# A change to a kernel

A Trainium2 kernel in Tile for eight cores. Each change is traced through the code before it is run; then its result is given, and at the end why.

## The inputs

From the reference program:

~~~python
D_MODEL = 1024
BATCH = 1
SEQ = 1024
DEPTH = 2
GRID_W = 64
N_MEM = 256
EPS = 1e-6
POOL_WIDTH = D_MODEL // 2
POOL_GROUPS = 4
POOL_GROUP_W = POOL_WIDTH // POOL_GROUPS
POOL_WINDOWS = (2, 4, 8, 16)
MLA_HEADS = 8
MLA_NOPE = 64
MLA_ROPE = 32
MLA_V = 64
MLA_QK = MLA_NOPE + MLA_ROPE
Q_LORA = D_MODEL // 4
KV_LORA = D_MODEL // 8
ROPE_THETA = 10000.0
Q_BLOCK = 128
W_IN_EVEN = POOL_WIDTH + Q_LORA + KV_LORA + MLA_ROPE
MIX_EVEN = POOL_WIDTH + MLA_HEADS * MLA_V
NA_HEADS = 16
NA_HEAD_DIM = 64
NA_KH = 8
NA_KW = 16
NA_WIDTH = NA_HEADS * NA_HEAD_DIM
MEM_HEADS = 4
MEM_HEAD_DIM = D_MODEL // MEM_HEADS
D_FF = 4 * D_MODEL
kernel_name = "hybrid_pool_mla_natten_encoder"
~~~

The reference program's inputs, by name, type and shape, before any split over the cores:

~~~text
x: bfloat16 [1, 1024, 1024]
mem: bfloat16 [1, 256, 1024]
mix_norm_g: bfloat16 [2, 1024]
xattn_norm_g: bfloat16 [2, 1024]
ff_norm_g: bfloat16 [2, 1024]
w_mem_q: bfloat16 [2, 1024, 1024]
mem_q_g: bfloat16 [2, 256]
w_mem_o: bfloat16 [2, 1024, 1024]
w_ff1: bfloat16 [2, 1024, 4096]
w_ff2: bfloat16 [2, 4096, 1024]
mem_tok_norm_g: bfloat16 [1024]
w_mem_kv: bfloat16 [1024, 2048]
mem_k_g: bfloat16 [256]
w_in_e: bfloat16 [1, 1024, 928]
pool_w: bfloat16 [1, 4, 128, 128]
pool_scale: bfloat16 [1, 512]
q_lora_g: bfloat16 [1, 256]
w_uq: bfloat16 [1, 256, 768]
kv_lora_g: bfloat16 [1, 128]
w_ukv: bfloat16 [1, 128, 1024]
mla_q_g: bfloat16 [1, 96]
mla_k_g: bfloat16 [1, 96]
w_out_e: bfloat16 [1, 1024, 1024]
w_qkv_o: bfloat16 [1, 1024, 3072]
na_q_g: bfloat16 [1, 64]
na_k_g: bfloat16 [1, 64]
na_rpb: bfloat16 [1, 16, 15, 31]
w_out_o: bfloat16 [1, 1024, 1024]
~~~

## The kernel

This version passes the check below. Parts that the changes do not touch are left out, as marked.

~~~python
import numpy as np
import concourse.bass as bass
from concourse import mybir
F32 = mybir.dt.float32
F16 = mybir.dt.float16
BF = mybir.dt.bfloat16
AF = mybir.ActivationFunctionType
OP = mybir.AluOpType
AX = mybir.AxisListType
EPS = 1e-6
GROUPS = [list(range(8))]
def input_shard_spec():
# ... lines 13 to 45 left out
def kernel(tc, ins, outs):
    nc = tc.nc
    V, S, P_, T = nc.vector, nc.scalar, nc.gpsimd, nc.tensor
# ... lines 49 to 52 left out
    msk_d = nc.inline_tensor(mask.astype(bfn))
# ... lines 54 to 56 left out
    RB, RA = 7, 5
    with tc.sbuf_pool(name="s", bufs=1) as sp, \
# ... lines 59 to 61 left out
        def sb(shape, dt, name, tag=None, bufs=1):
            return sp.tile(shape, dt, name=name, tag=tag or name, bufs=bufs)
        rot = {"big": [0, 2], "tp": [4, 5], "sm": [6, 7], "f1": [0, 1, 6, 7], "ab": [0, 1], "cd": [2, 3], "b3": [0, 2, 4], "b6": [6], "b7": [7], "b4": [4], "b5": [5], "k0": [0], "k2": [2], "k3": [3], "hp": [2, 3, 4, 5], "k1": [1]}
        cnt = {}
        def bank(kind, shape, dt, name):
            n = cnt.get(kind, 0)
            cnt[kind] = n + 1
            b = rot[kind][n % len(rot[kind])]
            return pp.tile(shape, dt, name=f"{name}_{kind}{n}", offset=b * 2048)
        def big(name):
            return bank("big", [128, 1024], F32, name)
        def sm(name, kind="sm"):
            return bank(kind, [128, 512], F32, name)
        def tp(name):
            return bank("tp", [128, 8, 128], F16, name)
        dma = nc.sync.dma_start
# ... lines 78 to 81 left out
        def ring(src, name, n=4, gate=None, act=False):
# ... lines 83 to 107 left out
        dma(out=xhb[0:8, :], in_=ins["x"][0, bass.ds((pid * 128 + 1016) % 1024, 8), :])
        dma(out=xhb[8:16, :], in_=ins["x"][0, bass.ds((pid * 128 + 128) % 1024, 8), :])
        ident = sb([128, 2, 128], F16, "ident")
        V.tensor_copy(out=ident[:], in_=identb[:])
        idb = identb[:, 0, :]
        idn = ident[:, 0, :]
# ... lines 114 to 126 left out
        sdma(out=grow[0:16, :], in_=ins["xattn_norm_g"][:].rearrange("l (k p) -> (l k) p", p=128))
        sdma(out=grow[16:32, :], in_=ins["ff_norm_g"][:].rearrange("l (k p) -> (l k) p", p=128))
        sdma(out=grow[32:40, :], in_=ins["mix_norm_g"][1].rearrange("(k p) -> k p", p=128))
        sdma(out=grow[40:48, :], in_=ins["mem_tok_norm_g"][:].rearrange("(k p) -> k p", p=128))
        sdma(out=grow[51:55, :], in_=ins["pool_scale"][0].rearrange("(g p) -> g p", p=128))
        wu = wp.tile([128, 4096], BF, name="wu", tag="ring", bufs=RB)
        wuq = wu[:, 0:1536].rearrange("p (k n) -> p k n", k=2)
        wukv = wu[:, 1536:2560]
        dma(out=wukv, in_=ins["w_ukv"][0])
        dma(out=wuq, in_=ins["w_uq"][0].rearrange("(k p) n -> p k n", p=128))
        wmkv = ring(ins["w_mem_kv"], "wmkv", 2)
        gq = bgain(ins["mla_q_g"][0], 96, "gq")
        gk = bgain(ins["mla_k_g"][0], 96, "gk")
        tabr = load([128, 32], F32, tab_d[bass.ds(pid * 128, 128), 0:32], "tabr")
        wina = ring(ins["w_in_e"][0, :, 0:512], "win_a")
        memb = sb([128, 2, 1024], BF, "memb", tag="at0")
        dma(out=memb[:], in_=ins["mem"][0].rearrange("(t p) d -> p t d", p=128))
        padd = dp.tile([32 * 128], BF, name="padd")
        dma(out=padd[:].rearrange("(p f) -> p f", p=32), in_=pad[:])
        tab = load([128, 640], F32, tab_d[bass.ds(pid * 128, 128), :], "tab")
        Traw = sb([128, 2, 960], BF, "Tb1")
        for a in range(2):
            for h in range(2):
                src = padd[:]
                src = bass.AP(src.tensor, src.offset + h * 2048 + (1 - a) * 128, [[1, 64], [128, 15], [1, 64]])
                dma(out=Traw[a * 64:(a + 1) * 64, h].rearrange("p (e c) -> p e c", e=15), in_=src)
        grow2 = sb([8, 128], BF, "grow2")
        sdma(out=grow2[0:2, :], in_=ins["mem_k_g"][:].rearrange("(g p) -> g p", p=128))
        sdma(out=grow2[2:6, :], in_=ins["mem_q_g"][:].rearrange("l (k p) -> (l k) p", p=128))
        for q_, nm in ((6, "na_q_g"), (7, "na_k_g")):
            for h in range(2):
                sdma(out=grow2[q_:q_ + 1, h * 64:(h + 1) * 64], in_=ins[nm][0:1, :])
        epst = sb([128, 1], F32, "epst")
        V.memset(epst[:], EPS)
        ones = sb([128, 128], BF, "ones")
        V.memset(ones[:], 1.0)
        id32 = sb([128, 128], F32, "id32")
        P_.tensor_copy(out=id32[:], in_=idn)
        blk = sb([128, 128], BF, "blk")
        P_.memset(blk[:], 0.0)
        P_.memset(blk[0:64, 0:64], 1.0)
        P_.memset(blk[64:128, 64:128], 1.0)
        c128 = sb([128, 128], BF, "c128")
        P_.memset(c128[:], 1.0 / 128)
        def cols(rows, n, name, kind):
            ps = bank(kind, [128, 8, 128], BF, name + "p")
# ... lines 173 to 176 left out
        def lnexp(out, in_, scale, bias, pw=-0.5):
            S.activation(out=out, in_=in_, func=AF.Ln, scale=scale, bias=bias)
            S.activation(out=out, in_=out, func=AF.Exp, scale=pw)
        def sumsq(src, name, rows=128):
            n = src.shape[-1]
            q = sb([rows, 1], F32, name + "q", tag="ssq", bufs=4)
            j = sb([128, 1024], F16, name + "j", tag="junk")
            S.activation(out=j[:rows, :n], in_=src, func=AF.Square, accum_out=q[:])
            return q
        def transp(src, n, dst, eng=None):
            rows = src.shape[0]
            ps = tp("tps")
            for k in range(n):
                T.transpose(ps[:, k, :rows], src[:, k * 128:(k + 1) * 128], idn[:rows, :rows])
            if eng is V:
                V.tensor_copy(out=dst, in_=ps[:, :n, :rows])
            else:
                S.copy(out=dst, in_=ps[:, :n, :rows])
# ... lines 195 to 199 left out
        def exchange(dst, src, pat="R p S f -> S p R f", repeat=False, mid=None):
            with tc.collective(replica_groups=GROUPS, shared_outs=[dst], sems=1) as cc:
                (rs,) = cc.sems
                kw = {"repeat": pat} if repeat else {"rearrange": pat}
                inc = cc.remote_dma_broadcast_einops(dst, src, remote_sem=rs, **kw)
                if mid is not None:
                    mid()
                cc.wait_inc(rs, inc, acquire=[dst])
        def slot(shape, dt, name):
            t = wp.tile([128, 4096], BF, name=name, tag="act", bufs=RA)
# ... lines 210 to 218 left out
        class Half:
            def __init__(self, tiles):
                self.t = tiles
            def __getitem__(self, k):
                return self.t[k // 4][:, k % 4, :]
        def proj(banks, w, rhs, halves=(0, 1)):
            for kh in halves:
                for i, ps in enumerate(banks):
                    for t in range(4):
                        for k in range(4 * kh, 4 * kh + 4):
                            T.matmul(ps[:, t * 128:(t + 1) * 128], lhsT=w(k, 4 * i + t), rhs=rhs[k], start=k == 0 and t == 0, stop=k == 7 and t == 3)
        def wsl(ws):
            return lambda k, n: ws[n // 4][:, k, (n % 4) * 128:(n % 4 + 1) * 128]
        def boundary(ys, g0_, gnext=None, fs=None):
            g = G8[:, g0_:g0_ + 8] if fs is None else Gf[:]
            hT = [sb([128, 4, 128], F16, f"hb{i}", tag=f"hi{i}") for i in range(2)]
            sq = [sb([128, 4, 128], BF, f"sqx{i}", tag=("po", "qr")[i]) for i in range(2)]
            for i in range(2):
                y3 = ys[i][:].rearrange("p (t n) -> p t n", t=4)
                for d in range(4):
                    V.scalar_tensor_tensor(out=hT[i][:, d, :], in0=y3[:, d, :], scalar=g[:, 4 * i + d:4 * i + d + 1], in1=xg[i][:, d, :], op0=OP.mult, op1=OP.add)
            for i in range(2):
                y3 = ys[i][:].rearrange("p (t n) -> p t n", t=4)
# ... lines 242 to 248 left out
            return Half(hT), Half(sq)
        def xattn_w(l, gate=None):
            return ([ring(ins["w_mem_q"][l, :, n * 512:(n + 1) * 512], f"wq{l}{n}", gate=gate) for n in range(2)],
                    [ring(ins["w_mem_o"][l, :, n * 512:(n + 1) * 512], f"wo{l}{n}", gate=gate) for n in range(2)])
        def pre(gcols):
            for i in range(2):
                P_.tensor_tensor(out=xg[i][:], in0=xT[i][:], in1=gcols[:, 4 * i:4 * i + 4].unsqueeze(2).to_broadcast([128, 4, 128]), op=OP.mult)
        def ends(ap):
            return ap.rearrange("p k (a b) -> p k a b", b=8)[:, :, 0:18:17, :]
        def ff_w1(l, ns, gates=(), mid=None):
            w = {}
            for i, n in enumerate(ns):
                w[n] = ring(ins["w_ff1"][l, :, n * 512:(n + 1) * 512], f"w1{l}{n}", act=n < 5, gate=gates[i] if i < len(gates) else None)
                if i == 2 and mid is not None:
                    mid()
            return w
        hi = [sb([128, 4, 144], F16, f"hi{i}") for i in range(2)]
        lo = [sb([128, 4, 144], F16, f"lo{i}") for i in range(2)]
        sqx0 = sb([128, 8, 144], BF, "sqx0", tag="U")
# ... lines 268 to 273 left out
        g0c = cols(grow0, 8, "g0c", "b6")
        for _ in range(3):
            T.matmul(wps[:], lhsT=warm[:, 0:128], rhs=warm[:], start=True, stop=True)
        xps = [bank(("b4", "b5")[i], [128, 4, 128], BF, f"xps{i}") for i in range(2)]
        for k in range(8):
            T.transpose(xps[k // 4][:, k % 4, :], xb[:, k * 128:(k + 1) * 128], idb)
        for _ in range(3):
            T.matmul(wps[:], lhsT=warm[:, 0:128], rhs=warm[:], start=True, stop=True)
        V.tensor_tensor(out=hi[0][:, :, own], in0=xps[0][:], in1=g0c[:, 0:4].unsqueeze(2).to_broadcast([128, 4, 128]), op=OP.mult)
        for k in range(4):
            S.mul(out=hi[1][:, k, own], in_=xps[1][:, k, :], mul=g0c[:, 4 + k:5 + k])
# ... lines 285 to 288 left out
        for i in range(2):
            S.copy(out=xT[i][:], in_=xps[i][:])
        cps0, cps1 = sm("cps0", "b6"), sm("cps1", "b7")
        krp = sm("krp", "k3")
# ... lines 293 to 305 left out
        xhps = bank("k1", [128, 8, 128], BF, "xhps")
# ... lines 307 to 309 left out
        Gk = cols(grow, 55, "G", "k2")
# ... lines 311 to 314 left out
        V.tensor_tensor(out=xhg[:], in0=xhps[:, :, 0:16], in1=g0c[:].unsqueeze(2).to_broadcast([128, 8, 16]), op=OP.mult)
        S.activation(out=ends(sqx0[:]), in_=xhps[:, :, 0:16].rearrange("p k (a b) -> p k a b", b=8), func=AF.Square)
# ... lines 317 to 321 left out
        csq = sb([128, 3, 128], BF, "csq")
        for t in range(3):
            ps, o, _ = cslot[t]
            S.mul(out=cT[0][t][:], in_=ps[:, o:o + 128], mul=Gk[:, 48 + t:49 + t])
        for t in range(3):
            ps, o, _ = cslot[t]
            V.scalar_tensor_tensor(out=cT[1][t][:], in0=ps[:, o:o + 128], scalar=Gk[:, 48 + t:49 + t], in1=cT[0][t][:], op0=OP.mult, op1=OP.subtract)
        S.activation(out=csq[:, 0, :], in_=cps0[:, 0:128], func=AF.Square)
        S.activation(out=csq[:, 1:3, :].rearrange("p a b -> p (a b)"), in_=cps1[:, 0:256], func=AF.Square)
        kr = sb([128, 32], F32, "kr")
        V.tensor_copy(out=kr[:], in_=krp[:, 0:32])
        pq, pk = slot([128, 8, 192], F16, "pq"), slot([128, 8, 256], F16, "pk")
        rq_, rk = slot([128, 8, 192], F16, "rq"), slot([128, 8, 256], F16, "rk")
        wm = slot([128, 2, 8, 256], BF, "wm")
        P_.tensor_tensor(out=wm[:, 0], in0=wmkv[:], in1=Gk[:, 40:48].unsqueeze(2).to_broadcast([128, 8, 256]), op=OP.mult)
# ... lines 337 to 339 left out
        kp = big("kps")
# ... lines 341 to 343 left out
        stx = bank("b4", [128, 512], F32, "stx")
        for k in range(8):
            T.matmul(stx[:, 0:1], lhsT=sqx0[:, k, own], rhs=ones[:, 0:1], start=k == 0, stop=k == 7)
        stp = bank("b5", [128, 512], F32, "stp")
# ... lines 348 to 356 left out
        for g2 in range(2):
            up = sm("ups", ("b6", "b7")[g2])
# ... lines 359 to 365 left out
            ups.append(up)
        X, eX, Ck, C, eCk, eC, cX, scX, vsc = [c1(n) for n in ("X", "eX", "Ck", "C", "eCk", "eC", "cX", "scX", "vsc")]
# ... lines 368 to 370 left out
        k3 = kp[:].rearrange("p (h d) -> p h d", h=8)
        sk = sb([128, 8, 96], F32, "skk", tag="sqt", bufs=2)
        S.activation(out=sk[:, :, 0:64], in_=k3[:, :, 0:64], func=AF.Square)
# ... lines 374 to 376 left out
        V.tensor_tensor(out=gqs[:, 0:64], in0=gqs[:, 0:64], in1=gk[:, 0:64], op=OP.mult)
        ts(X[:], stx[:, 0:1], 1.0 / 1024, EPS)
        ts(eX[:], X[:], EPS, None)
        V.reciprocal(out=cX[:], in_=X[:])
# ... lines 381 to 383 left out
        V.tensor_tensor(out=cX[:], in0=cX[:], in1=Ck[:], op=OP.mult)
        ks = c1("ks", 8)
        V.tensor_reduce(out=ks[:], in_=sk[:, :, 0:64], axis=AX.X, op=OP.add)
        V.tensor_tensor(out=krq[:], in0=krq[:], in1=cX[:], op=OP.mult)
# ... lines 388 to 394 left out
        V.tensor_tensor(out=qr0[:], in0=q3[:, :, 64:96], in1=gqs[:, 64:96].unsqueeze(1).to_broadcast([128, 8, 32]), op=OP.mult)
        qn = sb([128, 8, 64], F32, "qn")
        V.tensor_tensor(out=qn[:], in0=q3[:, :, 0:64], in1=gqs[:, 0:64].unsqueeze(1).to_broadcast([128, 8, 64]), op=OP.mult)
        S.copy(out=pq[:, :, 0:64], in_=qn[:])
        def rope(E, dst, src, nh, t):
            cb = tabr[:, 0:16].unsqueeze(1).to_broadcast([128, nh, 16])
            sn = tabr[:, 16:32].unsqueeze(1).to_broadcast([128, nh, 16])
# ... lines 402 to 409 left out
        rope(P_, qr[:], qr0[:], 8, sb([128, 4, 8, 16], F32, "qropet"))
        P_.tensor_copy(out=pq[:, :, 64:96], in_=qr[:])
        P_.tensor_tensor(out=pq[:, :, 160:192], in0=qr[:], in1=pq[:, :, 64:96], op=OP.subtract)
        kn = sb([128, 8, 64], F32, "kn")
        V.tensor_tensor(out=kn[:], in0=k3[:, :, 0:64], in1=rkh[:].unsqueeze(2).to_broadcast([128, 8, 64]), op=OP.mult)
        S.copy(out=pk[:, :, 0:64], in_=kn[:])
        S.mul(out=pk[:, :, 192:256], in_=k3[:, :, 64:128], mul=vsc[:])
        krg = sb([128, 1, 32], F32, "krg")
        V.scalar_tensor_tensor(out=krg[:, 0, :], in0=kr[:], scalar=scX[:], in1=gk[:, 64:96], op0=OP.mult, op1=OP.mult)
# ... lines 419 to 421 left out
        V.tensor_tensor(out=krh[:], in0=krr[:].to_broadcast([128, 8, 32]), in1=rkh[:].unsqueeze(2).to_broadcast([128, 8, 32]), op=OP.mult)
        V.tensor_tensor(out=pq[:, :, 96:160], in0=qn[:], in1=pq[:, :, 0:64], op=OP.subtract)
        V.tensor_copy(out=pk[:, :, 64:96], in_=krh[:])
        V.tensor_tensor(out=pk[:, :, 96:160], in0=kn[:], in1=pk[:, :, 0:64], op=OP.subtract)
        V.tensor_tensor(out=pk[:, :, 160:192], in0=krh[:], in1=pk[:, :, 64:96], op=OP.subtract)
        sq = sb([128, 8, 96], F32, "sqq", tag="sqt", bufs=2)
        S.activation(out=sq[:], in_=q3, func=AF.Square)
        memT = sb([128, 8, 256], BF, "memT", tag="at1")
        for t in range(2):
            mps = bank(("b4", "b5")[t], [128, 8, 128], BF, "mtp")
            for k in range(8):
                T.transpose(mps[:, k, :], memb[:, t, k * 128:(k + 1) * 128], idb)
            if t == 0:
                S.copy(out=memT[:, :, 0:128], in_=mps[:])
        qs = c1("qs", 8)
        V.tensor_reduce(out=qs[:], in_=sq[:], axis=AX.X, op=OP.add)
        V.tensor_copy(out=memT[:, :, 128:256], in_=mps[:])
        rqh = c1("rqh", 8)
        lnexp(rqh[:], qs[:], 1.0 / 96, eC[:])
        with tc.collective(replica_groups=GROUPS, shared_outs=[rq_[:], rk[:], rqa[:]], sems=3) as cc:
            for sem_, dst, src in zip(cc.sems, (rq_, rk, rqa), (pq[:], pk[:], rqh[:].unsqueeze(2))):
                cc.remote_dma_broadcast_einops(dst[:], src, remote_sem=sem_, rearrange="R p S f -> S p R f")
            wpool = sb([128, 4, 128], BF, "wpool")
            dma(out=wpool[:], in_=ins["pool_w"][0].rearrange("g c d -> c g d"))
            woute = [ring(ins["w_out_e"][0, :, n * 512:(n + 1) * 512], f"woute{n}", gate=rqh[:, 0:2]) for n in range(2)]
            xw0 = [[ring(ins["w_mem_q"][0, :, n * 512:(n + 1) * 512], f"wq0{n}", gate=rqh[:, 0:2]) for n in range(2)], []]
# ... lines 448 to 457 left out
        po = sb([128, 8, 64], F16, "po")
        ro = sb([128, 8, 64], F16, "ro")
        khi = hd[2][:96].rearrange("p a b -> p (a b)")
        klo = hd[3][:96].rearrange("p a b -> p (a b)")
        mk = [sb([128, 512], F16, f"mk{i}") for i in range(2)]
        mall = [slot([128, 8, 512], F16, f"mall{i}") for i in range(2)]
        G8 = sb([128, 48], F32, "G8")
        Gf = sb([128, 8], F32, "Gf")
        gmq = [c1(f"gmq{l}", 2) for l in range(2)]
        kmT = [[sb([128, 2, 2, 256], F16, f"kmT{i}{h}") for h in range(2)] for i in range(2)]
        vm = sb([128, 4, 512], F16, "vm")
        st_ = {}
        def scores(t):
            ps = bank("b3", [128, 1024], F32, "sps")
            for lh, rh, st, sp__ in ((hd[0], khi, True, False), (hd[1], khi, False, False), (hd[0], klo, False, True)):
                for n0 in (0, 512):
                    T.matmul(ps[:, n0:n0 + 512], lhsT=lh[:96, t, :], rhs=rh[:, n0:n0 + 512], start=st, stop=sp__)
            st_[t] = ps
        def soft(t):
            ps = st_[t]
            rq = rqa[:, t, :]
            mx = sb([128, 1], F32, "amx", bufs=4)
            V.tensor_reduce(out=mx[:], in_=ps[:], axis=AX.X, op=OP.max, negate=True)
            ts(mx[:], mx[:], rq, None)
            p = sb([128, 1024], F16, "ap", tag="p16", bufs=3)
# ... lines 483 to 500 stand in the diff
        mX, me, rr, rv = [sb([128, 2], F32, n) for n in ("mX", "me", "rr_", "rv")]
        mss, msk2 = sb([128, 2], F32, "mss"), sb([128, 2], F32, "mss2")
        mraw = sb([128, 2, 256], F32, "mraw", tag="qn")
        def sqacc(src, acc, name):
            j = sb([128, 1024], F16, name + "j", tag="junk")
            S.activation(out=j[:, :src.shape[-1]], in_=src, func=AF.Square, accum_out=acc)
        def mem_s(t):
            sqacc(memb[:, t, :], mss[:, t:t + 1], f"mm{t}")
        mp = bank("b3", [128, 1024], F32, "mps")
        def mem_m(pi):
# ... lines 511 to 513 left out
        def mem_c():
            S.copy(out=mraw[:], in_=mp[:].rearrange("p (t n) -> p t n", t=2)[:, :, 0:256])
            ts(mX[:], mss[:], 1.0 / 1024, EPS)
            ts(me[:], mX[:], EPS, None)
        def mem_r():
            for t in range(2):
                sqacc(mraw[:, t, :], msk2[:, t:t + 1], f"mk{t}")
            for t in range(2):
                S.activation(out=rr[:, t:t + 1], in_=msk2[:, t:t + 1], func=AF.Ln, scale=1.0 / 256, bias=me[:, t:t + 1])
            S.activation(out=rr[:], in_=rr[:], func=AF.Exp, scale=-0.5)
            lnexp(rv[:], mX[:], 1.0, 0.0)
        def mem_k():
            ts(rr[:], rr[:], tab[:, 560:561], None)
            V.scalar_tensor_tensor(out=rr[:], in0=rv[:], scalar=tab[:, 561:562], in1=rr[:], op0=OP.mult, op1=OP.add)
            for t in range(2):
                S.mul(out=mk[0][:, t * 256:(t + 1) * 256], in_=mraw[:, t, :], mul=rr[:, t:t + 1])
        def mem_l():
            for t in range(2):
                V.scalar_tensor_tensor(out=mk[1][:, t * 256:(t + 1) * 256], in0=mraw[:, t, :], scalar=rr[:, t:t + 1], in1=mk[0][:, t * 256:(t + 1) * 256], op0=OP.mult, op1=OP.subtract)
        def mem_x():
            with tc.collective(replica_groups=GROUPS, shared_outs=[mall[0][:], mall[1][:]], sems=2) as cc:
# ... lines 535 to 540 stand in the diff
            Gm = cols(grow2, 8, "Gm", "k2")
            ts(G8[:], Gk[:, 0:48], 0.125, None)
            ts(Gf[:], Gk[:, 32:40], 8.0, None)
            for l in range(2):
# ... lines 545 to 565 stand in the diff
            apb.append(ap_)
            for g in range(4):
                T.matmul(ap_[:, g * 128:(g + 1) * 128], lhsT=wpool[:, g, :], rhs=d16[:, g, :], start=True, stop=True)
        def pool_a():
            for g in range(4):
                S.mul(out=aT[:, g, :], in_=apb[0][:, g * 128:(g + 1) * 128], mul=Gk[:, 51 + g:52 + g])
        def heads(i):
            ps = bank("hp", [128, 8, 128], F16, "hps")
            for s_ in range(8):
                T.transpose(ps[:96, s_, :], (rq_, rk)[i // 2][:, s_, (i % 2) * 96:(i % 2 + 1) * 96], idn)
            if i % 2:
                S.copy(out=hd[i][:96], in_=ps[:96])
# ... lines 578 to 588 left out
        V.tensor_tensor(out=R144[:, 0:8], in0=R144[:, 0:8], in1=tab[:, 544:552], op=OP.mult)
        V.tensor_tensor(out=R144[:, 136:144], in0=R144[:, 136:144], in1=tab[:, 552:560], op=OP.mult)
        U = sb([128, 4, 144], F32, "U")
        for g2 in range(2):
            V.tensor_tensor(out=U[:, 2 * g2:2 * g2 + 2, :], in0=ups[g2][:, 0:288].rearrange("p (g n) -> p g n", g=2), in1=R144[:].unsqueeze(1).to_broadcast([128, 2, 144]), op=OP.mult)
        P_.tensor_tensor(out=s1[:, :, 0:143], in0=U[:, :, 0:143], in1=U[:, :, 1:144], op=OP.add)
        P_.tensor_tensor(out=s2[:, 1:4, 0:141], in0=s1[:, 1:4, 0:141], in1=s1[:, 1:4, 2:143], op=OP.add)
        P_.tensor_tensor(out=s3[:, :, 0:137], in0=s2[:, 2:4, 0:137], in1=s2[:, 2:4, 4:141], op=OP.add)
        P_.tensor_tensor(out=s4[:, 0:129], in0=s3[:, 1, 0:129], in1=s3[:, 1, 8:137], op=OP.add)
        srcs = [s1[:, 0, 7:135], s2[:, 1, 6:134], s3[:, 0, 4:132], s4[:, 0:128]]
        for g in range(4):
            P_.tensor_tensor(out=dpl[:, g], in0=srcs[g], in1=tab[:, 32 + g * 128:160 + g * 128], op=OP.mult)
        P_.tensor_tensor(out=d16[:], in0=dpl[:], in1=U[:, :, 8:136], op=OP.subtract)
# ... lines 602 to 637 stand in the diff
        oTm = sb([128, 4, 128], F16, "oTm", tag="oT0")
        ys0 = [sm(f"y{n}", "ab") for n in range(2)]
        cat = Half([aT, oTm])
        proj(ys0, wsl(woute), cat, (0,))
        wps = sm("kwro", "b4")
        for _ in range(6):
            T.matmul(wps[:], lhsT=idn, rhs=aT[:].rearrange("p a b -> p (a b)"), start=True, stop=True)
        transp(ro[:].rearrange("p a b -> p (a b)"), 4, oTm[:], eng=V)
        proj(ys0, wsl(woute), cat, (1,))
        hT, sq = boundary(ys0, 0, gnext=16)
        Tb = [sb([128, 2, 960], BF, "Tb0"), Traw]
        for h in range(2):
            P_.tensor_tensor(out=Tb[0][:, h].rearrange("p (e c) -> p e c", e=15), in0=Traw[:, h].rearrange("p (e c) -> p e c", e=15), in1=cmk[:, 0:64].unsqueeze(1).to_broadcast([128, 15, 64]), op=OP.add)
            P_.tensor_tensor(out=Tb[1][:, h].rearrange("p (e c) -> p e c", e=15), in0=Tb[0][:, h].rearrange("p (e c) -> p e c", e=15), in1=cmk[:, 64:79].unsqueeze(2).to_broadcast([128, 15, 64]), op=OP.add)
        front.__exit__(None, None, None)
        def colsum(sq, kind):
            ps = sm("cs", kind)
# ... lines 655 to 657 left out
        def rowsum(sq, kind):
            ps = sm("rs", kind)
# ... lines 660 to 662 left out
        def keep_warm(n, rhs, kind="cd"):
            ps = sm("kw", kind)
            for _ in range(n):
                T.matmul(ps[:], lhsT=idn, rhs=rhs, start=True, stop=True)
        def xattn(l, hT, sq, ws):
            wq, wo = ws
            kms = (kmT[0], kmT[1]) if l == 0 else (kmT[0],)
            qps = [sm(f"xq{n}", "cd") for n in range(2)]
            w1_ = lambda k, n: wq[1][:, k, n * 128:(n + 1) * 128]
            proj(qps[:1], wsl(wq), hT)
            proj(qps[1:], w1_, hT, (0,))
            cps = colsum(sq, "tp")
            proj(qps[1:], w1_, hT, (1,))
            eb = sb([128, 1], F32, "eb")
            qT = [sb([128, 4, 128], F16, f"xqT{i}", tag=("lo0", "lo1")[i]) for i in range(2)]
# ... lines 678 to 695 stand in the diff
                for hl in range(2):
# ... lines 697 to 752 stand in the diff
                xt = [sm(f"xtok{i}", "cd") for i in range(2)]
                xtok = sb([128, 1024], F32, "xtok", tag="at1")
            R = sb([128, 128], F32, "R")
            aa = [None] * 8
            for j, n in enumerate(w1):
                ps = sm("f1", "f1")
                proj([ps], lambda k, t: w1[n][:, k, t * 128:(t + 1) * 128], hT)
                if j == 0:
                    rps = rowsum(sq, "tp")
                    lnexp(R[:], rps[:, 0:128], 1.0 / 1024, epst[:])
                if j == 1 and final is not None:
# ... lines 764 to 767 left out
                a1 = sb([128, 4, 128], F16, "a1", bufs=2)
                V.scalar_tensor_tensor(out=a1[:], in0=ps[:].rearrange("p (t n) -> p t n", t=4), scalar=0.0, in1=R[:].unsqueeze(1).to_broadcast([128, 4, 128]), op0=OP.max, op1=OP.mult)
                a = sb([128, 4, 128], F16, f"aa{n}", tag=("s1", "s2", "U", "s3", "d16", "ro", "qr0", "krh")[n])
                S.activation(out=a[:], in_=a1[:], func=AF.Square)
                aa[n] = a
            if final is None:
                ys = [sm(f"fy{n}", "cd") for n in range(2)]
                for n in range(8):
                    w2 = ring(ins["w_ff2"][l, n * 512:(n + 1) * 512, :], f"w2{l}{n}", act=n >= 4)
                    for i in range(2):
                        for d in range(4):
                            for f in range(4):
                                T.matmul(ys[i][:, d * 128:(d + 1) * 128], lhsT=w2[:, f, (4 * i + d) * 128:(4 * i + d + 1) * 128], rhs=aa[n][:, f, :], start=n == 0 and f == 0 and d == 0, stop=n == 7 and f == 3 and d == 3)
                return ys
            w2 = [[ring(ins["w_ff2"][l, m * 1024:(m + 1) * 1024, n * 512:(n + 1) * 512], f"w2{l}{n}{m}", act=4 * n + m < 5) for m in range(4)] for n in range(2)]
            for n, c0, c1 in ((0, 0, 256), (0, 256, 512), (1, 512, 768), (1, 768, 896), (1, 896, 1024)):
                yp = sm("fo", "cd")
                for f in range(32):
                    T.matmul(yp[:, :c1 - c0], lhsT=aa[f // 4][:, f % 4, :], rhs=w2[n][f // 8][:, f % 8, c0 - n * 512:c1 - n * 512], start=f == 0, stop=f == 31)
                xo = sb([128, c1 - c0], BF, f"xout{c0}", tag={0: "mk0", 256: "oT0", 512: "mk1", 768: "po", 896: "oT1"}[c0])
                V.scalar_tensor_tensor(out=xo[:], in0=yp[:, :c1 - c0], scalar=64.0, in1=xtok[:, c0:c1], op0=OP.mult, op1=OP.add)
                final(xo, c0, c1)
        with tc.manual_schedule(engines={E_.PE, E_.DVE, E_.Activation}):
            ys = xattn(0, hT, sq, xw0)
            hT, sq = boundary(ys, 16, gnext=32)
        ys = ff(0, hT, sq, w1_0)
        wqkv_t = wp.tile([128, 4096], BF, name="wqkv", tag="ring", bufs=RB)
        wqkv = wqkv_t[:, :3072].rearrange("p (k s n) -> p k s n", k=8, s=3)
        for s_ in range(3):
            dma(out=wqkv[:, :, s_, :], in_=ins["w_qkv_o"][0, :, bass.ds(pid * 128 + s_ * 1024, 128)].rearrange("(k p) n -> p k n", p=128))
        hsz = (1, 1, 2, 2, 2)
        hall = [sb([128, 8, 128], F16, f"hall{j}", tag=f"at{j}") for j in range(2)] + [slot([128, 8, 256], F16, f"hall{j}") for j in range(2, 5)]
# ... lines 800 to 806 left out
        no = sb([128, 8, 128], F16, "no", tag="xb")
        hq = [sb([128, n, 128], F16, f"hq{j}", tag=("hi0", "hi1", "lo0", "lo1", "p16")[j], bufs=3 if j == 4 else 1) for j, n in enumerate(hsz)]
        hk = [(j, i) for j, n in enumerate(hsz) for i in range(n)]
        sqx = [sb([128, 4, 128], BF, f"sqx{i}", tag=("po", "qr")[i]) for i in range(2)]
        Ed = [sb([128, 4, 128], BF, f"Ed{i}", tag=f"mk{i}") for i in range(2)]
        nat = tc.manual_schedule(engines={E_.PE, E_.DVE, E_.Activation})
        nat.__enter__()
        V.scalar_tensor_tensor(out=gn[:], in0=Gm[:, 6:7], scalar=0.125, in1=Gm[:, 7:8], op0=OP.mult, op1=OP.mult)
        y3 = [y[:].rearrange("p (t n) -> p t n", t=4) for y in ys]
# ... lines 816 to 820 left out
        kwp = sm("kwq", "b4")
        for _ in range(10):
            T.matmul(kwp[:, :128], lhsT=idn, rhs=hq[0][:, 0, :], start=True, stop=True)
        for _ in range(8):
            T.matmul(kwp[:, :256], lhsT=idn, rhs=hq[2][:].rearrange("p a b -> p (a b)"), start=True, stop=True)
        qkps = [[sm(f"qk{s_}{t}", f"k{2 * s_ + t}") for t in range(2)] for s_ in range(2)]
        vps = [sm(f"vps{t}", f"b{6 + t}") for t in range(2)]
        def qk_mm(j, t):
            for s_ in range(2):
                for k, (jj, kk) in enumerate(hk):
                    if jj == j:
                        T.matmul(qkps[s_][t][:], lhsT=wqkv[:, k, s_, :], rhs=hall[j][:, 4 * t:4 * t + 4, kk * 128:(kk + 1) * 128], start=k == 0, stop=k == 7)
        with tc.collective(replica_groups=GROUPS, shared_outs=[h_[:] for h_ in hall] + [Xall[:]], sems=6) as cc:
            dsts = hall + [Xall]
# ... lines 835 to 842 left out
            wait(1)
            for j, t in ((0, 0), (0, 1), (1, 0), (1, 1)):
                qk_mm(j, t)
            cs = sm("cs1", "b6")
            sqh = Half(sqx)
            for k in range(8):
                T.matmul(cs[:, 0:1], lhsT=sqh[k], rhs=ones[:, 0:1], start=k == 0, stop=k == 7)
            V.tensor_copy(out=X1[:], in_=cs[:, 0:1])
            send(5)
            for j in range(2, 6):
                wait(j)
# ... lines 854 to 860 stand in the diff
                    T.matmul(vps[t][:, b * 128:(b + 1) * 128], lhsT=hall[j][:, 4 * t + b, kk * 128:(kk + 1) * 128], rhs=wqkv[:, k, 2, :], start=k == 0 and b == 0, stop=k == 7 and b == 3)
        def qk_sq(s_, t):
            q2 = sb([128, 512], BF, f"nsq{s_}{t}", tag=("ro", "krh", "oT0", "oT1")[2 * s_ + t])
            S.activation(out=q2[:], in_=qkps[s_][t][:], func=AF.Square)
            return q2
        def qk_ss(q2, t, n):
            ss = sm("nss", "tp")
            T.matmul(ss[:], lhsT=blk[:], rhs=q2[:], start=True, stop=False)
            T.matmul(ss[:], lhsT=ones[:], rhs=Ed[t][:].rearrange("p a b -> p (a b)"), start=False, stop=True)
            rr_ = sb([128, 512], F32, "nrr", tag=f"hd{n % 2 + 2}")
            lnexp(rr_[:], ss[:], 1.0 / 64, 0.0)
# ... lines 872 to 884 left out
        for t in range(2):
            V.tensor_tensor(out=Ed[t][:], in0=idb.unsqueeze(1).to_broadcast([128, 4, 128]), in1=Xe[:, 4 * t:4 * t + 4].unsqueeze(2).to_broadcast([128, 4, 128]), op=OP.mult)
# ... lines 887 to 897 left out
        def v_out(t):
            V.tensor_tensor(out=rv1[:, 4 * t:4 * t + 4, :], in0=vps[t][:].rearrange("p (t n) -> p t n", t=4), in1=rt[:, 4 * t:4 * t + 4].unsqueeze(2).to_broadcast([128, 4, 128]), op=OP.mult)
        un = {}
        def nscores(u):
# ... lines 902 to 911 left out
            ps = bank("b3", [128, nk], F32, "nsp")
# ... lines 913 to 918 left out
        def nsoft(u):
# ... lines 920 to 922 left out
            mx = sb([128, 1], F32, "nmx", bufs=4)
            V.tensor_reduce(out=mx[:], in_=ps[:, :nk], axis=AX.X, op=OP.max, negate=True)
            p = sb([128, 640], F16, f"np{u % 4}", tag=("sqt", "hd2", "qropet", "junk")[u % 4], bufs=2 if u % 4 == 0 else 1)
            rl = sb([128, 1], F32, "nrl", bufs=4)
            S.activation(out=p[:, :nk], in_=ps[:, :nk], func=AF.Exp, bias=mx[:], accum_out=rl[:])
            un[c, h] = (p, nk // 128, s0, rl)
        def nptrans(u):
            c, h = u // 2, u % 2
            p, nb, s0, rl = un[c, h]
            tps = bank("sm" if u < 14 else "b3", [128, 512], F32, "ntp")
            tv = tps[:].bitcast(F16)
            for b in range(nb):
                T.transpose(tv[:, b * 128:(b + 1) * 128], p[:, b * 128:(b + 1) * 128], idn)
            un[c, h] = (tps, nb, s0, rl)
        def ncopy(u, eng=None):
            c, h = u // 2, u % 2
            tps, nb, s0, rl = un[c, h]
            pT = sb([128, 8, 128], F16, "pT", bufs=3)
            (S.copy if h and eng is None else V.tensor_copy)(out=pT[:, 0:nb].rearrange("p a b -> p (a b)"), in_=tps[:].bitcast(F16)[:, 0:nb * 128])
            un[c, h] = (pT, tps, nb, s0, rl)
        def npv(u):
            c, h = u // 2, u % 2
            pT, tps, nb, s0, rl = un[c, h]
            o = tps[:, 384:448]
            for b in range(nb):
                T.matmul(o, lhsT=pT[:, b, :], rhs=rv1[:, s0 + b, h * 64:(h + 1) * 64], start=b == 0, stop=b == nb - 1)
        def nrecip(u):
            V.reciprocal(out=un[u // 2, u % 2][3][:], in_=un[u // 2, u % 2][3][:])
        def nnorm(u):
            c, h = u // 2, u % 2
            pT, tps, nb, s0, rl = un[c, h]
            if h:
                V.tensor_scalar(out=no[:, c, h * 64:(h + 1) * 64], in0=tps[:, 384:448], scalar1=rl[:], scalar2=None, op0=OP.mult)
            else:
                S.mul(out=no[:, c, h * 64:(h + 1) * 64], in_=tps[:, 384:448], mul=rl[:])
# ... lines 958 to 980 left out
            if u >= 5 and u % 2:
                nnorm(u - 4)
            if u >= 3 and u % 2:
                ncopy(u - 3)
        for u in (14, 15):
            nrecip(u)
            nptrans(u)
            ncopy(u, V)
        for u in (13, 14, 15):
            npv(u)
# ... lines 991 to 997 stand in the diff
            transp(nro[:, 4 * i:4 * i + 4, :].rearrange("p a b -> p (a b)"), 4, oT[i][:], eng=(V, S)[i])
        ys = [sm(f"ny{n}", "ab") for n in range(2)]
        proj(ys, wsl(wouto), Half(oT))
        hT, sq = boundary(ys, 8, gnext=24)
        with tc.manual_schedule(engines={E_.PE, E_.DVE, E_.Activation}):
            ys = xattn(1, hT, sq, xw)
            hT, sq = boundary(ys, 24)
        last = []
        def store(al, c0, c1):
            nc.sync.dma_start(out=out[0, :, c0:c1].rearrange("(r p) f -> p r f", p=128), in_=al[:])
        def final(xo, c0, c1):
            if c0 < 512:
                al = slot([128, 8, c1 - c0], BF, f"oall{c0}")
                exchange(al[:], xo[:], pat="R p f -> S p R f", repeat=True)
                store(al, c0, c1)
                return
            last.append(xo)
            if len(last) == 3:
                a2, a3 = slot([128, 8, 256], BF, "oall512"), slot([128, 8, 256], BF, "oall768")
                dsts_ = (a2[:], a3[:, :, 0:128], a3[:, :, 128:256])
                with tc.collective(replica_groups=GROUPS, shared_outs=[a2[:], a3[:]], sems=2) as cc:
                    for i in range(3):
# ... lines 1020 to 1026 stand in the diff
~~~

## The check

Each version is built for the chip and then run in the instruction-level simulator with its race detector on. The run must end, and the outputs must be finite and agree with the reference within bounds. A version can fail by a data race, a semaphore race, a deadlock, NaN or inf, wrong values, a read of memory that it has not written, or a refusal by the build. The simulator fills memory that was never written with NaN and refuses most reads of bytes that still belong to an earlier tile. Tile gives a tile its slot at its first write; tiles of one tag take their slots in the order in which the code first writes them, while other ready work may be reordered; a deadlock over slots is found when the kernel is built. The race detector takes semaphore waits and drains, with what follows from them, as order. Queue order serves between TensorE's matmuls and transposes, except in the row-tile case below; on another engine it does not order a compute instruction's write after an earlier compute instruction's read, whatever the distance. It also counts as data races, when nothing orders them, two engines on one PSUM bank and 32-partition quadrant, reads included; two matmuls from different row tiles of one tiling mode into one bank and quadrant; and two Pool instructions in which different Q7 cores both read or both write the same 16 partitions, the cores being counted from each operand's start partition. A wait on an engine's compute instruction covers its earlier compute instructions. Most reads of SBUF or PSUM bytes last written under another tensor's name are refused, padding included.

## Change 1, to the kernel above

~~~diff
--- before.py
+++ after.py
@@ -483,18 +483,18 @@
             ri = sb([128, 1], F32, "ari", bufs=4)
             S.activation(out=p[:], in_=ps[:], func=AF.Exp, bias=mx[:], scale=rq, accum_out=ri[:])
             st_[t] = (p, ri)
-        def ptrans(t):
+        def ptrans(t, kind="b6"):
             p, ri = st_[t]
             pT = sb([128, 8, 128], F16, "pT", bufs=3)
-            tps = bank("b6", [128, 8, 128], F16, "atp")
+            tps = bank(kind, [128, 8, 128], F16, "atp")
             for k in range(8):
                 T.transpose(tps[:, k, :], p[:, k * 128:(k + 1) * 128], idn)
             V.reciprocal(out=ri[:], in_=ri[:])
             V.tensor_copy(out=pT[:], in_=tps[:])
             st_[t] = (pT, ri)
-        def pv(t):
+        def pv(t, kind="b7"):
             pT, ri = st_[t]
-            o = sm("ops", "b7")
+            o = sm("ops", kind)
             for s_ in range(8):
                 T.matmul(o[:, :64], lhsT=pT[:, s_, :], rhs=rk[:, s_, 192:256], start=s_ == 0, stop=s_ == 7)
             S.mul(out=po[:, t, :], in_=o[:, :64], mul=ri[:])
@@ -535,6 +535,12 @@
                 for i in range(2):
                     cc.remote_dma_broadcast_einops(mall[i][:], mk[i][:], remote_sem=cc.sems[i], repeat="R p f -> S p R f")
                 xw0[1] += [ring(ins["w_mem_o"][0, :, n * 512:(n + 1) * 512], f"wo0{n}", gate=mk[1][:, 0:2]) for n in range(2)]
+                w5t = wp.tile([128, 4096], BF, name="w105", tag="ring", bufs=RB)
+                w5 = w5t[:].rearrange("p (k n) -> p k n", k=8)
+                w5s = ins["w_ff1"][0, :, 5 * 512:6 * 512].rearrange("(k p) n -> p k n", p=128)
+                w105.append((w5t, w5, w5s))
+                for k in (0, 2):
+                    dma(out=w5[:, k:k + 2, :], in_=w5s[:, k:k + 2, :])
                 for i in range(2):
                     cc.wait_inc(cc.sems[i], 16, acquire=[mall[i][:]])
         def gains():
@@ -545,21 +551,19 @@
                 V.tensor_tensor(out=gmq[l][:], in0=Gm[:, 0:2], in1=Gm[:, 2 + 2 * l:4 + 2 * l], op=OP.mult)
             pre(G8[:, 0:8])
             return Gm
-        hips = []
-        def mem_T(hp):
-            for i in range(2):
-                kps = bank((("k1", "k3"), ("k2", "b5"))[i][hp], [128, 8, 128], F16, "kmps")
-                for hh in range(2):
-                    for dd in range(2):
-                        for t in range(2):
-                            T.transpose(kps[:, hh * 4 + dd * 2 + t, :], mall[i][:, 2 * hp + hh, t * 256 + dd * 128:t * 256 + (dd + 1) * 128], idn)
-                if i == 0:
-                    hips.append(kps)
-                else:
-                    V.tensor_copy(out=kmT[i][hp][:].rearrange("p a b c -> p (a b c)"), in_=kps[:].rearrange("p a b -> p (a b)"))
-        def mem_hi():
-            for hp in range(2):
-                S.copy(out=kmT[0][hp][:].rearrange("p a b c -> p (a b c)"), in_=hips[hp][:].rearrange("p a b -> p (a b)"))
+        mtps = []
+        w105 = []
+        def mem_t(i, hp, kind):
+            kps = bank(kind, [128, 8, 128], F16, "kmps")
+            for hh in range(2):
+                for dd in range(2):
+                    for t in range(2):
+                        T.transpose(kps[:, hh * 4 + dd * 2 + t, :], mall[i][:, 2 * hp + hh, t * 256 + dd * 128:t * 256 + (dd + 1) * 128], idn)
+            mtps.append((i, hp, kps))
+        def mem_c2():
+            for i, hp, kps in mtps:
+                (S.copy if i == 0 else V.tensor_copy)(out=kmT[i][hp][:].rearrange("p a b c -> p (a b c)"), in_=kps[:].rearrange("p a b -> p (a b)"))
+            V.tensor_copy(out=vm[:], in_=mall[0][:, 4:8, :])
         apb = []
         def pool_o():
             ap_ = bank("k0", [128, 512], F32, "aps")
@@ -602,36 +606,48 @@
         mem_m(1)
         mem_c()
         mem_r()
-        for t in range(11):
-            if t < 8:
-                scores(t)
-            if t == 7:
-                pv(t - 3)
-                soft(t)
-                ptrans(t - 2)
-                continue
-            if 2 <= t <= 9:
+        for t in range(7):
+            scores(t)
+            if t >= 2:
                 ptrans(t - 2)
             if t >= 3:
                 pv(t - 3)
-            if t < 8:
-                soft(t)
+            soft(t)
             if t == 0:
                 mem_k()
             if t == 1:
                 mem_l()
                 mem_x()
-            if t == 8:
-                pool_o()
-                mem_T(0)
-            if t == 9:
-                pool_a()
-                mem_T(1)
-        mem_hi()
-        V.tensor_copy(out=vm[:], in_=mall[0][:, 4:8, :])
+        scores(7)
+        pv(4)
+        soft(7)
+        ptrans(5)
+        kwd = sm("kwd", "k0")
+        for _ in range(4):
+            T.matmul(kwd[:], lhsT=idn, rhs=mk[0][:], start=True, stop=True)
+        pool_o()
+        ptrans(6, "k1")
+        pv(5)
+        pool_a()
+        mem_t(0, 0, "k2")
+        ptrans(7)
+        pv(6)
+        mem_t(1, 0, "k3")
+        pv(7, "k1")
+        mem_t(0, 1, "b4")
+        mem_t(1, 1, "b5")
+        mem_c2()
         w1_0 = {}
         cmk = sb([128, 79], BF, "cmk")
-        exchange(ro[:], po[:], mid=lambda: w1_0.update(ff_w1(0, (0, 5, 1, 2, 3, 4, 6, 7), [po[:, 7, 0:2]], mid=lambda: dma(out=cmk[:], in_=msk_d[:]))))
+        def after_ro():
+            w5t, w5, w5s = w105[0]
+            P_.tensor_copy(out=w5t[:].rearrange("p (c x) -> p c x", c=4)[:, 2:4, 0:2], in_=po[:, 7, 0:2].unsqueeze(1).to_broadcast([128, 2, 2]))
+            for k in (4, 6):
+                dma(out=w5[:, k:k + 2, :], in_=w5s[:, k:k + 2, :])
+            w1_0[5] = w5
+            w1_0.update(ff_w1(0, (0, 1, 2, 3, 4, 6, 7), [po[:, 7, 0:2]]))
+            dma(out=cmk[:], in_=msk_d[:])
+        exchange(ro[:], po[:], mid=after_ro)
         qz = [sb([128, 8, 128], F16, f"qz{h}", tag=f"hd{h}") for h in range(2)]
         for h in range(2):
             P_.memset(qz[h][(1 - h) * 64:(2 - h) * 64], 0.0)
@@ -678,18 +694,22 @@
             sqq = [sb([128, 4, 128], BF, f"xsq{i}", tag=("qropet", "junk")[i]) for i in range(2)]
             oT = [sb([128, 4, 128], F16, f"xoT{i}", tag=f"oT{i}") for i in range(2)]
             r2s = [sb([128, 2], F32, f"xr2{i}") for i in range(2)]
-            mxs = [sb([128, 2], F32, f"xmx{i}") for i in range(2)]
-            lss = [sb([128, 2], F32, f"xl{i}") for i in range(2)]
+            mxs = [sb([128, 1], F32, f"xmx{h}") for h in range(4)]
+            lss = [sb([128, 1], F32, f"xl{h}") for h in range(4)]
             ps_ = [sb([128, 1024], F16, "xp", tag="p16", bufs=3) for i in range(2)]
+            pT = [sb([128, 8, 128], F16, "pT", bufs=3) for i in range(2)]
+            pTh = [pT[h // 2][:, 2 * (h % 2):2 * (h % 2) + 2, :] for h in range(4)]
+            pth = [ps_[h // 2][:, (h % 2) * 256:(h % 2 + 1) * 256] for h in range(4)]
             q4 = [q_[:].rearrange("p (h d n) -> p h d n", h=2, d=2) for q_ in qps]
+            sps = [bank(kind, [128, 256], F32, "xs") for kind in ("b6", "b7", "k0", "k1")]
+            ops = []
             def square(i):
                 S.activation(out=sqq[i][:].rearrange("p a b -> p (a b)"), in_=qps[i][:], func=AF.Square)
-            def scores(i, sp_, hl):
-                h = 2 * i + hl
+            def scores(h):
                 j = 0
                 for km in kms:
                     for dd in range(2):
-                        T.matmul(sp_[:, hl * 256:(hl + 1) * 256], lhsT=qT[i][:, 2 * hl + dd, :], rhs=km[h // 2][:, h % 2, dd, :], start=j == 0, stop=j == 2 * len(kms) - 1)
+                        T.matmul(sps[h][:], lhsT=qT[h // 2][:, 2 * (h % 2) + dd, :], rhs=km[h // 2][:, h % 2, dd, :], start=j == 0, stop=j == 2 * len(kms) - 1)
                         j += 1
             def norms(i):
                 qss = sm("xss", "tp")
@@ -697,56 +717,74 @@
                     for dd in range(2):
                         T.matmul(qss[:, hl:hl + 1], lhsT=sqq[i][:, 2 * hl + dd, :], rhs=ones[:, 0:1], start=dd == 0, stop=dd == 1)
                 lnexp(r2s[i][:], qss[:, 0:2], 1.0, eb[:])
-            def rowmax(i, sp_):
-                V.tensor_reduce(out=mxs[i][:], in_=sp_[:].rearrange("p (h m) -> p h m", h=2), axis=AX.X, op=OP.max, negate=True)
-                V.tensor_tensor(out=mxs[i][:], in0=mxs[i][:], in1=r2s[i][:], op=OP.mult)
-            def expo(i, sp_):
-                for hl in range(2):
-                    S.activation(out=ps_[i][:, hl * 256:(hl + 1) * 256], in_=sp_[:, hl * 256:(hl + 1) * 256], func=AF.Exp, bias=mxs[i][:, hl:hl + 1], scale=r2s[i][:, hl:hl + 1], accum_out=lss[i][:, hl:hl + 1])
-            def normal(i):
-                V.reciprocal(out=lss[i][:], in_=lss[i][:])
-                for hl in range(2):
-                    V.tensor_scalar(out=ps_[i][:, hl * 256:(hl + 1) * 256], in0=ps_[i][:, hl * 256:(hl + 1) * 256], scalar1=lss[i][:, hl:hl + 1], scalar2=None, op0=OP.mult)
-            def pvx(i, pT):
-                ops = sm("xo", "cd")
-                for hl in range(2):
-                    for dv in range(2):
-                        for mt in range(2):
-                            T.matmul(ops[:, (2 * hl + dv) * 128:(2 * hl + dv + 1) * 128], lhsT=vm[:, 2 * i + hl, mt * 256 + dv * 128:mt * 256 + (dv + 1) * 128],
-                                     rhs=pT[:, 2 * hl + mt, :], start=mt == 0, stop=mt == 1)
-                return ops
-            def qgain(i):
-                V.tensor_tensor(out=qT[i][:].rearrange("p (h d) n -> p h d n", h=2), in0=q4[i], in1=gmq[l][:].unsqueeze(1).unsqueeze(3).to_broadcast([128, 2, 2, 128]), op=OP.mult)
-            qgain(0)
+            def rowmax(h):
+                V.tensor_reduce(out=mxs[h][:], in_=sps[h][:], axis=AX.X, op=OP.max, negate=True)
+                V.tensor_tensor(out=mxs[h][:], in0=mxs[h][:], in1=r2s[h // 2][:, h % 2:h % 2 + 1], op=OP.mult)
+            def expo(h):
+                S.activation(out=pth[h], in_=sps[h][:], func=AF.Exp, bias=mxs[h][:], scale=r2s[h // 2][:, h % 2:h % 2 + 1], accum_out=lss[h][:])
+            def normal(h):
+                V.reciprocal(out=lss[h][:], in_=lss[h][:])
+                V.tensor_scalar(out=pth[h], in0=pth[h], scalar1=lss[h][:], scalar2=None, op0=OP.mult)
+            def trans(h):
+                tps = bank("tp", [128, 2, 128], F16, "xtp")
+                for m in range(2):
+                    T.transpose(tps[:, m, :], pth[h][:, m * 128:(m + 1) * 128], idn)
+                return tps
+            def tcopy(h, tps):
+                V.tensor_copy(out=pTh[h], in_=tps[:])
+            def pvx(h):
+                hl = h % 2
+                if hl == 0:
+                    ops.append(sm("xo", "cd"))
+                for dv in range(2):
+                    for mt in range(2):
+                        T.matmul(ops[-1][:, (2 * hl + dv) * 128:(2 * hl + dv + 1) * 128], lhsT=vm[:, h, mt * 256 + dv * 128:mt * 256 + (dv + 1) * 128],
+                                 rhs=pTh[h][:, mt, :], start=mt == 0, stop=mt == 1)
+                if hl:
+                    S.copy(out=oT[h // 2][:].rearrange("p a b -> p (a b)"), in_=ops[-1][:])
+            V.tensor_tensor(out=qT[0][:].rearrange("p (h d) n -> p h d n", h=2), in0=q4[0], in1=gmq[l][:].unsqueeze(1).unsqueeze(3).to_broadcast([128, 2, 2, 128]), op=OP.mult)
             square(0)
             V.tensor_scalar(out=eb[:], in0=cps[:, 0:1], scalar1=EPS * 4 / 1024, scalar2=EPS * EPS * 4, op0=OP.mult, op1=OP.add)
-            qgain(1)
+            norms(0)
+            scores(0)
             square(1)
-            s0_, s1_ = sm("xs", "sm"), sm("xs", "sm")
-            norms(0)
-            scores(0, s0_, 0)
-            scores(0, s0_, 1)
-            rowmax(0, s0_)
-            scores(1, s1_, 0)
+            for dd in range(2):
+                S.mul(out=qT[1][:].rearrange("p (h d) n -> p h d n", h=2)[:, :, dd, :], in_=q4[1][:, :, dd, :], mul=gmq[l][:, dd:dd + 1])
+            scores(1)
             norms(1)
-            scores(1, s1_, 1)
-            expo(0, s0_)
-            rowmax(1, s1_)
-            expo(1, s1_)
-            keep_warm(5, qT[1][:].rearrange("p a b -> p (a b)"), "ab")
-            pTs = [sb([128, 8, 128], F16, "pT", bufs=3) for i in range(2)]
+            rowmax(0)
+            rowmax(1)
+            scores(2)
+            scores(3)
+            expo(0)
+            expo(1)
+            rowmax(2)
+            expo(2)
             normal(0)
-            transp(ps_[0][:, :512], 4, pTs[0][:, 0:4], eng=V)
-            keep_warm(2, ps_[0][:, 0:512], "ab")
-            o0 = pvx(0, pTs[0])
-            S.copy(out=oT[0][:].rearrange("p a b -> p (a b)"), in_=o0[:])
+            kwp_ = sm("kw", "tp")
+            for _ in range(3):
+                T.matmul(kwp_[:], lhsT=idn, rhs=qT[1][:].rearrange("p a b -> p (a b)"), start=True, stop=True)
+            t0_ = trans(0)
+            rowmax(3)
+            expo(3)
+            tcopy(0, t0_)
             normal(1)
-            transp(ps_[1][:, :512], 4, pTs[1][:, 0:4], eng=V)
-            keep_warm(1, ps_[1][:, 0:512], "ab")
-            o1 = pvx(1, pTs[1])
-            S.copy(out=oT[1][:].rearrange("p a b -> p (a b)"), in_=o1[:])
+            t1_ = trans(1)
+            pvx(0)
+            normal(2)
+            tcopy(1, t1_)
+            t2_ = trans(2)
+            pvx(1)
+            normal(3)
+            tcopy(2, t2_)
+            t3_ = trans(3)
+            tcopy(3, t3_)
+            pvx(2)
             ys = [sm(f"xy{n}", "ab") for n in range(2)]
-            proj(ys, wsl(wo), Half(oT))
+            ho = Half(oT)
+            wo1_ = lambda k, n: wo[1][:, k, n * 128:(n + 1) * 128]
+            pvx(3)
+            proj(ys, wsl(wo), ho)
             return ys
         def ff(l, hT, sq, w1, final=None):
             if final is not None:
@@ -854,7 +892,7 @@
         pre(G8[:, 8:16])
         wouto = [ring(ins["w_out_o"][0, :, n * 512:(n + 1) * 512], f"wouto{n}", gate=hall[4][:, 0, 0:2]) for n in range(2)]
         xw = xattn_w(1, hall[4][:, 0, 0:2])
-        w1f = ff_w1(1, (0, 1, 2, 5), [hall[4][:, 0, 0:2]] * 4)
+        w1f = ff_w1(1, (0, 1, 2), [hall[4][:, 0, 0:2]] * 3)
         def v_mm(t):
             for k, (j, kk) in enumerate(hk):
                 for b in range(4):
@@ -991,7 +1029,7 @@
             nnorm(u)
         nat.__exit__(None, None, None)
         nro = sb([128, 8, 128], F16, "nro", tag="hd3")
-        exchange(nro[:], no[:], mid=lambda: w1f.update(ff_w1(1, (3, 4, 6, 7), [no[:, 7, 64:66]] * 2)))
+        exchange(nro[:], no[:], mid=lambda: w1f.update(ff_w1(1, (5, 3, 4, 6, 7), [no[:, 7, 64:66]] * 3)))
         keep_warm(8, no[:, 4:8, :].rearrange("p a b -> p (a b)"))
         oT = [sb([128, 4, 128], F16, f"noT{i}", tag=f"oT{i}") for i in range(2)]
         for i in range(2):
@@ -1020,7 +1058,6 @@
                         cc.remote_dma_broadcast_einops(dsts_[i], last[i][:], remote_sem=cc.sems[min(i, 1)], repeat="R p f -> S p R f")
                     cc.wait_inc(cc.sems[0], 16, acquire=[a2[:]])
                     cc.wait_inc(cc.sems[1], 32, acquire=[a3[:]])
-                V.tensor_copy(out=a2[0:1, 0, 0:1], in_=a2[0:1, 0, 0:1])
                 store(a2, 512, 768)
                 store(a3, 768, 1024)
         ff(1, hT, sq, w1f, final)
~~~

### Trace

1. Inventory of the diff.
 - `ptrans`/`pv` take a bank kind.
 - `mem_x` allocates `w105` (tag "ring") and starts two DMAs into it.
 - `mem_T`/`mem_hi` become `mem_t`/`mem_c2`.
 - The attention loop stops at t=6 and its tail is unrolled over banks 0 to 7, with `kwd` matmuls added.
 - `after_ro` gates and finishes `w105`, loads the other `w1` tiles, then `cmk`.
 - `xattn` works per head: `sps` on b6, b7, k0, k1; `[128,1]` statistics; transposes on "tp"; `xo` on "cd".
 - `w1f` tile 5 moves into the later exchange.
 - The V self-copy on `a2` goes.

2. `ptrans`/`pv`, counts. After the loop, ptrans 0..4 and pv 0..3 are done. The tail does pv4, ptrans5, ptrans6, pv5, ptrans7, pv6, pv7, so each index appears once and each pv(t) follows ptrans(t). For pT (bufs=3), ptrans(7) takes pT4's slot, and pv(4) has already read it. For p16 (3), soft(7) takes p4's slot, read by ptrans(4) in trip t=6. For `ari` (4), ri7 takes ri3's slot, used up by pv(3). All are free in program order.

3. Banks in the tail. Taking `mp` as the first "b3" tile in the printed code, it has banks 0-1, so scores 0, 1, 2 have 2-3, 4-5, 0-1, and scores 5, 6, 7 have 0-1, 2-3, 4-5.
 - Bank 0: `kwd` follows scores(5), whose readers in soft(5) come earlier; `pool_o` then reuses it, TensorE after TensorE.
 - Bank 1: ptrans(6,"k1") after scores(5); then pv(7,"k1") after V's copy in ptrans(6).
 - Banks 2, 3: mem_t(0,0) and mem_t(1,0) after soft(6).
 - Banks 4, 5: mem_t(0,1) and mem_t(1,1) after soft(7).
 - Bank 6: ptrans(7) after the copy of ptrans(5). Bank 7: pv5 and pv6, each after the earlier S.mul.
 
 Two engines on one bank is a hardware collision by the Trainium skill's PSUM page, but here each bank holds one live tile, and a successor's first matmul waits for its predecessor's readers.

4. Can the tail's fixed order deadlock? PE: scores7, pv4, ptrans5, kwd, pool_o, ptrans6, pv5, mem_t, ptrans7, pv6, mem_t, pv7, mem_t, mem_t. ACT: mul4, exp7, mul5, pool_a, mul6, mul7, copies. DVE: max7, copy5, copy6, copy7, then the mem copies. Each edge points to an earlier item: ptrans7 needs exp7 and copy5; pv7 needs copy7 and bank 1, freed by copy6. No back edge is found.

5. `mem_t` values. The index `hh * 4 + dd * 2 + t` and the source slice equal the removed ones. `kps` holds 8*128 = 1024 columns and kmT[i][hp] 2*2*256 = 1024. `mtps` has all four (i, hp) pairs before `mem_c2()`. `mall` is read after `cc.wait_inc(cc.sems[i], 16, acquire=[mall[i][:]])`. `vm` is still written from mall[0]. `mtps` and `w105` are bound before the first call at t=1.

6. `w105`: is a ring slot free? Seven slots. At `mem_x` the live ring tiles are woute0/1, wq00/01, wo00/01, six in all, and w105 is the seventh. Earlier printed tiles (`wu`, `wmkv`, `win_a`) feed products before the loop. The body of `ring` is left out; tiles with `act=True` seem to use the five "act" slots, and this is not decisive because 5 preceded 6 and 7 before as well.

7. `w105` bytes. k=0,2 write elements 0..2047 from DRAM. The gate view has c=4, x=1024; `[:, 2:4, 0:2]` touches 2048, 2049, 3072 and 3073. DMAs k=4 and k=6 write 2048..3071 and 3072..4095, covering the gate bytes, ordered after the Pool write by the overlap on the same tile. All 4096 elements hold weights before the first matmul of `ff`. Pool reads SBUF F16 `po` and writes BF in SBUF, which is legal, with both operands starting at partition 0.

8. Could the new order of `w1_0` matter? `w1_0[5] = w5` is inserted first, so `ff` iterates 5, 0, 1, 2, 3, 4, 6, 7. `aa[n]` is indexed by n, the R computation by j == 0, and the `w2` loop by n, so the sum keeps its pairing. Tag "ro" for n=5 is free after `transp(ro...)`. `cmk` is now issued after tiles 6 and 7, which wait for woute slots; those free at `proj(ys0, wsl(woute), cat, (1,))`, which needs no `cmk`. Its Pool readers come later, so there is no cycle.

9. `xattn` banks. `sps` on 6, 7, 0, 1: the incoming `ys` in 0 and 1 is read by `boundary` before, and the last "sm" tiles were read too. `ys` "xy" reuses 0/1 after expo(2) and expo(3). "cd": xq0, xq1, then xo for heads 0 and 2; xo of head 0 replaces xq0 (read by qT[0] and square(0)), and that of head 2 replaces xq1 (read by square(1) and the S.mul pair). "tp" alternates A, B: cps A, xss0 B, xss1 A, kw B, trans0 A, trans1 B, trans2 A, trans3 B. Trans2 waits for tcopy(0), trans3 for tcopy(1), both earlier on DVE.

10. `xattn` order. DVE: qT0, eb, max0, max1, max2, normal0, max3, tcopy0, normal1, normal2, tcopy1, normal3, tcopy2, tcopy3. PE: norms0, scores0, scores1, norms1, scores2, scores3, kw, trans0, trans1, pvx0, trans2, pvx1, trans3, pvx2, pvx3, proj. ACT: square0, lnexp0, square1, mul, mul, lnexp1, expo0..3, copy0, copy1. normal0 needs expo0, which needs max0; trans3 needs normal3; tcopy2 needs trans2, which needs normal2 and tcopy0. ACT's oT copy 0 follows pvx1 and comes after expo3, which waits only for max3. The graph is acyclic.

11. `xattn` values. qT[1] on ScalarE multiplies `q4[1][:, :, dd, :]` by `gmq[l][:, dd:dd + 1]`, the same factor as the broadcast. `pTh[h]` covers slots 2*(h%2) and the next; `pvx` reads `pTh[h][:, mt, :]`. In `xo`, each 128-column group is closed before the next start, so the cleared has_written bits lose nothing: the Trainium skill's PSUM page says a start clears bits, not data. All 512 columns are written before the S.copy at hl=1. `proj` reads `oT` after both copies.

12. `w1f`: the early call loads 0, 1, 2, the later one 5, 3, 4, 6, 7, with three gates for 5, 3, 4. Dict order and ring order are as before.

13. Removed `a2` copy: does the store lose an order? `cc.wait_inc(cc.sems[0], 16, acquire=[a2[:]])` still precedes `store(a2, 512, 768)`, the form `exchange` plus `store(al, c0, c1)` uses for c0 < 512. `a3` keeps its wait for 32. The removed line moved one element onto itself, so no value changes.

14. Weighing. No fault is found. The riskiest new access is the split load of `w105`, closed by the DMAs at k=4 and k=6 covering the gate bytes and by the single free ring slot; next is the "tp" alternation, closed by tcopy(0) and tcopy(1) preceding trans2 and trans3. What remains is the unseen body of `ring` and small SBUF growth. The version is expected to pass.

Verdict before the run: it passes the check (chance of passing: 82 in 100).

### Result

The version passed the check.

## Why change 1 passed

A near version read memory that it had not written, or went out of bounds:

~~~text
concourse.bass_interp.WorkerFailure: Worker process crashed during simulation: 1 (exit code 1), 2 (exit code 1), 3 (exit code 1), 4 (exit code 1), 5 (exit code 1), 6 (exit code 1), 7 (exit code 1), 8 (exit code 1)
Worker 1 raised RuntimeError: Attempt to read data for sbuf tensor xmx2_1348 (id: 191) accessed memory that's uninitialized
(The other workers' errors are in this exception's `raised`, and on stderr.)
~~~

From that version to this one:

~~~diff
--- before.py
+++ after.py
@@ -757,7 +757,8 @@
             scores(2)
             scores(3)
-            for h in range(4):
-                expo(h)
+            expo(0)
+            expo(1)
             rowmax(2)
+            expo(2)
             normal(0)
             kwp_ = sm("kw", "tp")
@@ -766,4 +767,5 @@
             t0_ = trans(0)
             rowmax(3)
+            expo(3)
             tcopy(0, t0_)
             normal(1)
~~~

The riskiest place is the per-head softmax. `mxs` becomes four `[128,1]` tiles, `xmx0` to `xmx3`. Each is first written by its own `rowmax(h)` and read as `bias=mxs[h][:]` in `expo(h)`. Tile takes dependencies from the order in which the code traces accesses, so the write has to be traced first.

The code issues `rowmax(0)`, `rowmax(1)`, then `expo(0)`, `expo(1)`, then `rowmax(2)`, `expo(2)`, and later `rowmax(3)`, `expo(3)` after `t0_ = trans(0)`. Every bias therefore has a traced writer for its reader on ScalarE to wait on.

The near version ran `for h in range(4): expo(h)` before `rowmax(2)`. There, `expo(2)` read `mxs[2]` with no earlier write traced, so no wait could exist. The message names `xmx2_1348` as uninitialized, which is that bias tile, and all eight workers failed. `expo(3)` had the same defect with `xmx3`; the message does not reach it.

The rule comes from the message and the check: most reads of bytes never written are refused, this bias read among them. The other operands of `expo` are earlier in both versions: `norms(0)` and `norms(1)` fill `r2s`, and `scores(2)` and `scores(3)` fill the banks. `accum_out` fills `lss[h]` before `normal(h)` reads it.

On a chip. No chip run of this version is shown, and a pass in the simulator leaves that open.

The trace in hindsight. The forecast was right. Step 10 came nearest to deciding it: its queue lists carry max2 and max3, and it says expo3 "waits only for max3". It names the pairs for heads 0 and 3 but never pairs `expo(2)` with `rowmax(2)`, and it asks about deadlock rather than whether each `xmx` tile has a writer traced before its reader. Step 14 put the risk elsewhere.

Step 6 rested on a guess about the left-out body of `ring`, as it admits. The pass settles that doubt for the build and simulator only.

To carry over. When one statistics tile is split into one per head and the producer and consumer calls are interleaved by hand, check for every head that the call that first writes the tile is traced before the call that reads it.
